# A change to a kernel

A Trainium2 kernel in raw Bass. Each change is traced through the code before it is run; then its result is given, and at the end why.

## The inputs

From the reference program:

~~~python
D_MODEL = 1024
BATCH = 1
SEQ = 1024
DEPTH = 1
DEC_BATCH = 1
DEC_SEQ = 512
PAST_LEN = 128
D_MIX = D_MODEL
D_RWKV = D_MIX // 2
RWKV_HEAD = 64
RWKV_HEADS = D_RWKV // RWKV_HEAD
D_HGRN = D_MIX - D_RWKV
HGRN_HEAD = 128
HGRN_HEADS = D_HGRN // HGRN_HEAD
DECAY_LORA = 64
AAA_LORA = 64
GATE_LORA = 128
HGRN_CHUNK = 32
N_GROUPS = 4
EXPERTS_PER_GROUP = 8
N_EXPERTS = N_GROUPS * EXPERTS_PER_GROUP
TOP_K_IN_GROUP = 2
D_EXPERT = 512
MOE_BLOCK = 128
NORM_EPS = 1e-6
HGRN_NORM_EPS = 1e-5
LNX_EPS = RWKV_HEAD * 1e-5
C_R = 0
C_K = C_R + D_RWKV
C_V = C_K + D_RWKV
C_WD = C_V + D_RWKV
C_AD = C_WD + 2 * DECAY_LORA
C_GD = C_AD + 2 * AAA_LORA
C_RWKV_END = C_GD + GATE_LORA
C_Q = C_RWKV_END
C_F = C_Q + D_HGRN
C_I = C_F + 2 * D_HGRN
C_G = C_I + D_HGRN
D_IN = C_G + D_HGRN
kernel_name = "hymba_rwkv7_hgrn2_hmoe_encoder"
~~~

The reference program's inputs, by name, type and shape:

~~~text
x_prompt: float32 [1, 1024, 1024]
x_sample: float32 [1, 512, 1024]
norm1_w: float32 [1, 1024]
w_in: float32 [1, 1024, 4480]
mu_shift: float32 [1, 1920]
rwkv_w0: float32 [1, 2, 512]
rwkv_w2: float32 [1, 2, 64, 512]
rwkv_a0: float32 [1, 2, 512]
rwkv_a2: float32 [1, 2, 64, 512]
rwkv_g2: float32 [1, 128, 512]
rwkv_k_k: float32 [1, 512]
rwkv_k_a: float32 [1, 512]
rwkv_r_k: float32 [1, 8, 64]
rwkv_lnx_w: float32 [1, 512]
rwkv_lnx_b: float32 [1, 512]
hgrn_lb: float32 [2, 2, 512]
hgrn_gnorm_w: float32 [1, 128]
w_out: float32 [1, 1024, 1024]
norm2_w: float32 [1, 1024]
router_group_w: float32 [1, 1024, 4]
router_group_b: float32 [1, 4]
router_expert_w: float32 [1, 1024, 32]
router_expert_b: float32 [1, 32]
moe_w_gate: float32 [1, 32, 1024, 512]
moe_w_up: float32 [1, 32, 1024, 512]
moe_w_down: float32 [1, 32, 512, 1024]
final_norm_w: float32 [1024]
~~~

## The kernel

This version passes the check below. Parts that the changes do not touch are left out, as marked.

~~~python
from contextlib import ExitStack
import numpy as np
import concourse.bass as bass
from concourse import mybir
F32 = mybir.dt.float32
I32 = mybir.dt.int32
U32 = mybir.dt.uint32
ALU = mybir.AluOpType
ACT = mybir.ActivationFunctionType
AX_X = mybir.AxisListType.X
P = 128
D = 1024
# ... lines 13 to 15 left out
SPAN = 512
SPANS = T // SPAN
TILES = T // P
CH = 32
CHUNKS = T // CH
DR = 512
RH = 64
PAIRS = DR // P
# ... lines 24 to 36 left out
GATED = 2
COLS = [(h, q) for h in range(PAIRS) for q in range(4)] + [(h, 4) for h in range(GATED, PAIRS)]
TILES_P = SEQ_P // P
def mirror(t):
    return TILES_P - 1 - t if t < TILES_P else TILES_P + TILES - 1 - t
FINISHED = [t for c in range(TILES) for t in sorted({c, mirror(c)}) if max(t, mirror(t)) == c]
# ... lines 43 to 48 left out
    last = SEQ_P // CH - 1
    return last - c if c <= last else last + CHUNKS - c
WAY = (slice(None), slice(None, None, -1))
class Marks:
    def __init__(self, sem, names, base=0):
        self.sem, self.names, self.base, self.k = sem, names.split(), base, 0
    def inc(self, name):
        assert self.names[self.k] == name, (self.names[self.k], name)
        self.k = (self.k + 1) % len(self.names)
        return self.sem, 1
    def ago(self, name, step, back):
        return None if isinstance(step, int) and step < back else self.at(name, step - back)
    def at(self, name, step):
        return self.sem, step * len(self.names) + (self.base + self.names.index(name) + 1)
# ... lines 63 to 69 left out
    def full(self, key):
        return (self.made, self.use[key] + 1) if key in self.use else None
    def done(self, key):
        return (self.read, self.use[key] + 1) if key in self.use else None
class Kernel:
    def __init__(self, nc, args, outs, upto):
        self.nc, self.a, self.outs, self.upto = nc, args, outs, upto
        self.ctx = ExitStack()
        self.spent = []
    def sem(self, name):
        handle = self.nc.alloc_semaphore(name)
        self.spent.append(handle)
        return handle
# ... lines 83 to 122 left out
            self.unit = sb("unit", [P, NBLK + 4], I32)
# ... lines 124 to 153 left out
    def scan_tiles(self, sb, stage):
        G, NC = 2 * PAIRS, P // CH
# ... lines 156 to 158 left out
    def first_chunk(self, top):
        G = 2 * PAIRS
# ... lines 161 to 163 left out
    def x1_of(self, t):
        return self.y[:, :, t * P:(t + 1) * P]
# ... lines 166 to 170 left out
    def waits(self, eng, *waits):
        for w in waits:
            if w is not None:
                eng.wait_ge(*w)
# ... lines 175 to 206 left out
    def norm_and_project_rwkv(self):
# ... lines 208 to 210 left out
        at = [s * SPAN if s < SEQ_P // SPAN else s * SPAN + 2 for s in range(SPANS)]
        W = T + 2
        with ExitStack() as ctx:
            sb = lambda n, s, dt=F32: ctx.enter_context(nc.sbuf_tensor(n, s, dt))
            psum = lambda n: ctx.enter_context(nc.psum_tensor(n, [P, SPAN], F32))
# ... lines 216 to 225 left out
            RING, RING_S = 6, 4
# ... lines 227 to 240 left out
            four = ctx.enter_context(nc.psum_tensor("r_four", [P, 4, SPAN], F32))
# ... lines 242 to 245 left out
            ss, rs, nw = sb("n_ss", [P, TILES]), sb("n_rs", [P, TILES]), sb("n_w", [P, KT])
# ... lines 247 to 290 left out
            with nc.Block() as block:
# ... lines 292 to 398 left out
                def _(eng):
# ... lines 400 to 406 left out
                    def proj(g, q, only=range(SPANS)):
                        for s in only:
                            k = place(g, q, s)
                            if g == 0 and q == 0:
                                self.waits(eng, dve_t.at("turned", (s + 1) * SPAN // P - 1))
                            waits = [(w_loaded[q], g * 16 + 16)] if s == 0 else []
                            if k >= 3:
                                waits.append(act_ev.at(f"e{k - 3}", g))
                            elif g:
                                waits.append(act_ev.at(f"e{k + 6}", g - 1))
                            if waits:
                                self.hold_pe(eng, *waits)
                            for c in range(KT):
                                last = nc.tensor.matmul(pp[k % SPANS][:], wcol[q][:, c], self.hT[:, c, s * SPAN:(s + 1) * SPAN],
                                                        start=c == 0, stop=c == KT - 1)
                            last.then_inc(*pe_proj.inc(f"p{k}"))
                    def norm(v):
                        if v < NORMS:
                            self.waits(eng, act_norm.at("sq", v), dve_norm.ago("kk", v, 1))
                            for i in range(SPAN // P):
                                last = nc.tensor.matmul(pn[:, 2 * i:2 * i + 2], ksq[:, i * P:(i + 1) * P],
                                                        self.headsum[:, 0:P:RH], start=True, stop=True)
                            last.then_inc(*pe_norm.inc("ss"))
# ... lines 430 to 482 left out
                    def hgrn(n):
                        self.waits(eng, (self.h_w_loaded[0], 16), act_gate.at("gate", 3 + n))
                        for c in range(KT):
                            last = nc.tensor.matmul(pp[n][:], wcol[2][:, c], self.hT[:, c, n * SPAN:(n + 1) * SPAN],
                                                    start=c == 0, stop=c == KT - 1)
                        last.then_inc(self.h_units, 1)
                    def first():
                        for t in range(4):
                            turn_x(t)
                        for s in range(SPANS):
                            for q in range(3):
                                proj(0, q, (s,))
                                for t in range(2 * place(0, q, s) + 4, min(2 * place(0, q, s) + 6, TILES)):
                                    turn_x(t)
# ... lines 497 to 504 stand in the diff
                        for s in range(SPANS):
# ... lines 506 to 518 left out
                def _(eng):
# ... lines 520 to 532 left out
                    def evac(g, q, only=range(SPANS)):
                        for s in only:
                            k = place(g, q, s)
                            eng.wait_ge(*pe_proj.at(f"p{k}", g))
                            if s == 0 and g:
                                eng.wait_ge(*dve_mix.at(f"mixed{q}", g - 1))
                            nc.scalar.activation(raw[q][:, at[s] + 1:at[s] + 1 + SPAN], pp[k % SPANS][:], ACT.Copy
                                                 ).then_inc(*act_ev.inc(f"e{k}"))
# ... lines 541 to 619 left out
                    evac(1, 0)
                    evac(1, 1)
# ... lines 622 to 629 stand in the diff
                            aux(j, s, 3 * j + s == 0)
# ... lines 631 to 663 left out
                def _(eng):
# ... lines 665 to 712 left out
                    def norm_kk(v):
                        if v < NORMS:
                            j, s = divmod(v, SPANS)
                            self.waits(eng, pe_norm.at("turned", v), pool_aux.at("b1", v - SPANS) if v >= SPANS else None)
                            nc.vector.scalar_tensor_tensor(kk[:, s * SPAN:(s + 1) * SPAN],
                                                           mixed[(j + 1) % 2][0][:, at[s]:at[s] + SPAN], k_k[:, j:j + 1],
                                                           pn[:], ALU.mult, ALU.mult).then_inc(*dve_norm.inc("kk"))
# ... lines 720 to 769 left out
                    mix(1, 0, 1)
# ... lines 771 to 778 stand in the diff
                        for s in range(SPANS):
# ... lines 780 to 784 left out
    def mix_rwkv_project_hgrn(self, spent):
        nc = self.nc
        a_in = self.a
        G = 2 * PAIRS
        M = G // 2
        RING = 4
# ... lines 791 to 797 left out
        with ExitStack() as ctx:
            sb = lambda n, s, dt=F32: ctx.enter_context(nc.sbuf_tensor(n, s, dt))
            psum = lambda n, s: ctx.enter_context(nc.psum_tensor("m_ps_" + n, s, F32))
# ... lines 801 to 859 left out
            kq_stored, v_stored, g_stored, dc_stored = ([self.sem(f"h_{n}_stored{u}") for u in range(2)]
                                                        for n in ("kq", "v", "g", "dc"))
            pe_h = Marks(self.h_units, "unit")
# ... lines 863 to 868 stand in the diff
            dve_q = Marks(self.sem("h_dve_q"), "Q0 K0 Q1 K1 Q2 K2")
            FILLED = 3 + 5 * (P // CH) + 3
# ... lines 871 to 897 left out
            with nc.Block() as block:
# ... lines 899 to 918 left out
                def _(sp):
# ... lines 920 to 941 left out
                    def store_o(c):
                        self.waits(sp, act_c.at("O", c))
                        for d in range(2):
                            chunks = slice(c - 3, c + 1), slice(step_of(c), step_of(c - 3) + 1)
                            by_pos = self.ytok[d].rearrange("(c t) (pos n) -> t pos c n", t=CH, pos=2)[:, :, chunks[d]]
                            for pos in range(2):
                                sp.dma_start(by_pos[:, pos, WAY[d]], oacc[c // 4 % 2][quad[2 * pos + d]].rearrange(
                                    "t c w n -> t c (w n)")).then_inc(out_stored, 16)
# ... lines 950 to 999 left out
# ... lines 1000 to 1012 stand in the diff
                    units = [(d, i, w, c) for d in range(2) for i in range(2) for w in range(2) for c in range(2)]
                    by_turn = [(i, d, w, c) for i in range(2) for d in range(2) for w in range(2) for c in range(2)]
                    def project(it, lo, hi):
                        for p in range(sent(it, lo), sent(it, hi)):
# ... lines 1017 to 1029 left out
                            if c == 3 and COLS[ki][1] == 1:
                                self.waits(eng, act_h.at("unit", place(ki, si)))
                                for i in range(SPAN // P):
                                    last = nc.tensor.transpose(pp[1 - n % 2][:, i * P:(i + 1) * P],
# ... lines 1034 to 1042 stand in the diff
                            r, g = heads[c ^ w], 4 * d + 2 * i + w
                            last = nc.tensor.matmul(ps_s[heads[c], w, 2 * d + i], kb[a % 2][r, g], ar[a % RING][r, g],
                                                    start=True, stop=True)
                        last.then_inc(*pe_s.inc("S"))
                    def power(ps, u, i):
                        for j in range(PAIRS):
                            for q in quad:
# ... lines 1050 to 1054 left out
                                else:
                                    last = nc.tensor.matmul(ps[q, j, CH:2 * CH], pw[u][q, j], px[u][q, j, CH:],
# ... lines 1057 to 1062 stand in the diff
                                           for k in range(2)]:
# ... lines 1064 to 1124 left out
                def _(eng):
                    with nc.allow_non_contiguous_dma(reason="small weights, channel-major"):
                        for i, dst in ((0, lb0), (1, lb1)):
# ... lines 1128 to 1137 stand in the diff
                    def unit(k, s, turned):
                        h, q = COLS[k]
                        self.waits(eng, pe_h.at("unit", place(k, s, turned)))
                        src = pp[(SPANS * k + s) % 2][:]
                        if q == 0:
                            nc.scalar.activation(iraw[s][:], src, ACT.Copy).then_inc(*act_h.inc("unit"))
                        elif turned:
                            self.waits(eng, (v_stored[s % 2], 16 * 5 * (h * (2 - s % 2) + s // 2)))
                            nc.scalar.activation(vst[s % 2][:], src, ACT.Copy).then_inc(*act_h.inc("unit"))
                        elif q == 1:
                            self.waits(eng, dve_q.at(f"Q{s}", 2 * h - 1) if h else None)
                            nc.scalar.activation(qs[:, span(s)], src, ACT.Silu).then_inc(*act_h.inc("unit"))
                        elif q == 4:
                            self.waits(eng, (g_stored[s % 2], 16 * ((h - GATED) * (2 - s % 2) + s // 2)))
                            nc.scalar.activation(gst[s % 2][:], src, ACT.Silu).then_inc(*act_h.inc("unit"))
                        else:
                            m = 2 * h + q - 2
                            self.waits(eng, act_e.at(f"ek{s}", m - 2) if m >= 2 else None)
                            nc.scalar.activation(fl[m % 2][:, span(s)], src, ACT.Sigmoid).then_inc(*act_h.inc("unit"))
# ... lines 1157 to 1163 left out
                    def exps(m, s):
                        d, u = m % 2, (3 * m + s) % 2
                        self.waits(eng, dve_s.at(f"clamp{s}", m), (kq_stored[u], 16 * ((3 * m + s) // 2)))
                        rel = split(fl[m % 2][:, span(s)])
                        nc.scalar.activation(kqst[u][:, 1, WAY[d]], rel, ACT.Exp).then_inc(*act_e.inc(f"eq{s}"))
                        nc.scalar.activation(kqst[u][:, 0, WAY[d]], rel, ACT.Exp, scale=-1.0).then_inc(*act_e.inc(f"ek{s}"))
# ... lines 1170 to 1177 stand in the diff
                            self.waits(eng, pe_c.at("R", c))
                            nc.scalar.activation(rs[:].rearrange("p (i w) v -> p w i v", w=2), ps_ru, ACT.Copy
# ... lines 1180 to 1369 left out
    def routing_tiles(self, sb):
        NT = 2
# ... lines 1372 to 1378 left out
        self.cleared = self.sem("q_cleared")
# ... lines 1380 to 1383 left out
        self.elg, self.rest, self.cand = (sb("q_" + n, [P, NT, EG]) for n in ("elg", "rest", "cand"))
# ... lines 1385 to 1387 left out
        self.before = [sb(f"q_before{u}", [P, NT, NE]) for u in range(2)]
# ... lines 1389 to 1403 left out
        wide = lambda ap, n: ap.unsqueeze(2).broadcast_to((P, NT, n))
# ... lines 1405 to 1478 left out
        v.tensor_scalar(self.inv[:], self.e2[:], 1.0, None, ALU.add).then_inc(*dve.inc("add"))
# ... lines 1480 to 1505 left out
    def mix_hgrn_project_out(self):
        nc = self.nc
        a = self.a
        G = 2 * PAIRS
        NC = P // CH
        KY = 2 * PAIRS
        EPS_R, EPS_H, EPS_2 = RH * 1e-5, 1e-5, 1e-6
        ITEMS = PAIRS * SPANS
        UNITS = ITEMS + TILES
        LAST_PAIR = TILES // 2 - 1
        RING_B, RING_G, RING_X = 2, 2, 3
        EARLY = 6
        with ExitStack() as ctx:
            sb = lambda n, s, dt=F32: ctx.enter_context(nc.sbuf_tensor(n, s, dt))
            psum = lambda n, s: ctx.enter_context(nc.psum_tensor("o_ps_" + n, s, F32))
# ... lines 1521 to 1578 left out
            act_sq = Marks(self.sem("o_act_sq"), "sq")
            act_root = Marks(self.sem("o_act_root"), "root")
            dve_inv = Marks(self.sem("o_dve_inv"), "inv")
            dve_var = Marks(self.sem("o_dve_var"), "sumsq var")
# ... lines 1583 to 1591 stand in the diff
            is_r = lambda k: k < ITEMS
            span = lambda s: slice(s * SPAN, (s + 1) * SPAN)
            tile = lambda t: slice(t * P, (t + 1) * P)
            hgrn = lambda t: y[:, PAIRS:, tile(t)]
            gated_h = lambda n: bank_x.done(("wide", ITEMS + n))
# ... lines 1597 to 1604 left out
            def goes_to(c, d):
                t = mirror(c) if d else c
                return t, t < mirror(t) if d else t > mirror(t)
# ... lines 1608 to 1613 stand in the diff
            FIRST_OUT = [TILES_P, mirror(TILES_P), TILES_P + 1, mirror(TILES_P + 1)]
            def upper(n):
# ... lines 1616 to 1681 stand in the diff
                def run(name, *args):
# ... lines 1683 to 1712 stand in the diff
                    gap(c - 1, budget)
                    run("out", c, 0)
# ... lines 1715 to 1720 left out
                    if c + 2 < TILES:
                        run("prep", c + 2)
# ... lines 1723 to 1728 stand in the diff
            schedule(turn_k=lambda c, d: bank_k.claim(("t", c, d)), grow=lambda c, d: bank_k.claim(("kv", c, d)),
                     out=lambda c, d: bank_o.claim(("o", c, d)),
                     n_wide=lambda k: bank_x.claim(("wide", k)), turn=lambda n, h: bank_x.claim(("turn", n, h)),
                     routed=lambda n: bank_y.claim(("logits", n)),
                     rank=lambda g: bank_y.claim(("rank", g)))
            with nc.Block() as block:
# ... lines 1735 to 1767 left out
                        nc.gpsimd.tensor_tensor(rwkv(n), rwkv(n), by_k(x[:, 0:SPAN]), ALU.add).then_inc(*pool_x.inc("low"))
                        nc.gpsimd.tensor_tensor(upper(n), upper(n), by_k(x[:, SPAN:]), ALU.add).then_inc(*pool_x.inc("high"))
                    schedule(r_sum=r_sum, r_add=r_add, place=lambda g: self.scatter(pool, g))
                @block.sync
                def _(sp):
# ... lines 1773 to 1789 left out
                    def load_g(k):
# ... lines 1791 to 1793 left out
                        if is_r(k):
                            self.waits(sp, dve_r.ago("gated", k, RING_G))
                            for dst, src_of in ((bv, self.bonusv), (gt, self.rgate)):
                                sp.dma_start(by_k(dst[u][:]), src_of[:, :, tile(FINISHED[k])].rearrange("j p t -> p j t")
                                             ).then_inc(g_loaded[u], 16)
# ... lines 1799 to 1804 stand in the diff
                    def load_x(n):
                        if n < TILES:
                            u = n % RING_X
                            if n >= EARLY:
                                self.waits(sp, bank_x.full(("turn", n - RING_X, 1)), (h2_stored[u], n // RING_X * 16))
# ... lines 1810 to 1816 left out
                    def x1(n):
                        t = FINISHED[n]
                        self.waits(sp, dve_x.at("x1", n))
                        for r in (t, TILES) if n == 0 else (t,):
                            sp.dma_start(self.total[r * P:(r + 1) * P].rearrange("p (k n) -> p k n", k=KY), self.x1_of(t)
                                         ).then_inc(total_stored, 16)
# ... lines 1823 to 1878 left out
                def _(eng):
# ... lines 1880 to 1927 left out
                    def r_half(n, h):
                        if n == 0 and h == 1:
                            eng.wait_ge(wout_loaded[0], 16 * PAIRS)
                        self.waits(eng, dve_r.at("gated", n), act_r.ago(f"half{h}", n, 1))
                        for k in range(PAIRS):
                            last = nc.tensor.matmul(ps_out[:, h * SPAN:(h + 1) * SPAN], y[:, k, tile(FINISHED[n])],
                                                    wout[:, k, h * SPAN:(h + 1) * SPAN], start=k == 0, stop=k == PAIRS - 1)
# ... lines 1935 to 1949 stand in the diff
# ... lines 1950 to 1953 left out
                    def routed(n):
# ... lines 1955 to 1965 left out
                def _(eng):
# ... lines 1967 to 1975 left out
                    def n_sq(k):
                        self.waits(eng, dve_var.ago("sumsq", k, 2))
                        if is_r(k):
                            self.waits(eng, pool_sum.at("sum", k))
                            nc.scalar.activation(by_k(sq[k % 2][:]), rwkv(k), ACT.Square).then_inc(*act_sq.inc("sq"))
                        else:
# ... lines 1982 to 1988 stand in the diff
                    def n_wide(k):
                        if is_r(k):
                            self.waits(eng, bank_x.full(("wide", k)), (scales_loaded, 16 * 3))
# ... lines 1992 to 1999 left out
                    def x1(n):
                        self.waits(eng, dve_x.at("x1", n))
                        if n < RING_X:
                            self.waits(eng, pool_x.at("high", n + RING_X))
                        elif n < EARLY:
# ... lines 2005 to 2017 stand in the diff
                    nc.vector.memset(ps_s[:], 0.0).then_inc(cleared, 1)
                    nc.vector.memset(state[1], 0.0).then_inc(cleared, 1)
                    by_chunk = lambda ap: ap.rearrange("p g (n t) -> p g n t", t=CH)
                    def count():
                        self.waits(eng, self.index.at("made", 0))
                        nc.vector.tensor_copy(self.below[:], self.count_i[:]).then_inc(*self.index.inc("count"))
# ... lines 2024 to 2029 left out
# ... lines 2030 to 2045 stand in the diff
                                                decay[:, :, c * NC + 1:c * NC + 2].broadcast_to((P, G, CH)), ALU.mult
                                                ).then_inc(*dve_s.inc("k1"))
                        nc.vector.tensor_tensor(by_chunk(k2(c)), by_chunk(k[:, :, 0:2 * CH]),
                                                to2[:, :, c].unsqueeze(3).broadcast_to((P, G, 2, CH)), ALU.mult
                                                ).then_inc(*dve_s.inc("k2"))
# ... lines 2051 to 2058 stand in the diff
                            eng.wait_ge(filled, FILLED)
                        self.waits(eng, pe_s.at("S", c), bank_o.full(("o", c - 2, 1)))
# ... lines 2061 to 2074 left out
                    def out(c, d):
                        t, second = goes_to(c, d)
                        if second:
                            self.waits(eng, bank_o.full(("o", c, d)), bank_o.done(("o", mirror(c), 1 - d)))
                            nc.vector.tensor_tensor(hgrn(t), hgrn(t), ps_o[:], ALU.add).then_inc(bank_o.read, 1)
# ... lines 2080 to 2086 stand in the diff
                        nc.vector.tensor_scalar(r, r, 1.0 / width, small, ALU.mult, ALU.add).then_inc(*dve_var.inc("var"))
                    def n_inv(k):
# ... lines 2089 to 2107 left out
                        nc.vector.tensor_tensor(rwkv(k), rwkv(k), by_k(gt[u][:]), ALU.mult).then_inc(*dve_r.inc("gated"))
                    def n_wide(k):
                        if not is_r(k):
                            u, rows = k % RING_G, hgrn(FINISHED[k - ITEMS])
                            self.waits(eng, bank_x.full(("wide", k)), (scales_loaded, 16 * 3),
# ... lines 2113 to 2129 stand in the diff
                                                ).then_inc(*dve_t.inc("meansq"))
                    def h2n(n):
# ... lines 2132 to 2140 left out
                    def choose(g, part):
                        if part == 0:
                            self.waits(eng, bank_y.done(("logits", 2 * g + 1)))
# ... lines 2144 to 2151 stand in the diff
        NJ = (T - 1) // P
        with ExitStack() as ctx:
            sb = lambda n, s, dt=F32: ctx.enter_context(nc.sbuf_tensor("q_" + n, s, dt))
            part_i, even_i, limit_i = sb("part_i", [P, 1], I32), sb("even_i", [P, NBLK // 2], I32), sb("limit_i", [P, NJ], I32)
            part, even, limit = sb("part", [P, 1]), sb("even", [P, NBLK // 2]), sb("limit", [P, NJ])
# ... lines 2157 to 2159 left out
            which, begun_at, unit_f, rounds_f = (sb(n, [P, 1]) for n in ("which", "begun_at", "unit_f", "rounds_f"))
            begun = sb("begun", [P, NBLK // 2])
# ... lines 2162 to 2210 left out
                    v.tensor_copy(part[:], part_i[:]).then_inc(*dve.inc("part"))
# ... lines 2212 to 2228 left out
                    v.tensor_reduce(which[:], past[:], AX_X, ALU.add).then_inc(*dve.inc("which"))
# ... lines 2230 to 2236 left out
                    v.tensor_scalar(which[:], which[:], float(NE - 1), None, ALU.min).then_inc(*dve.inc("last"))
# ... lines 2238 to 2243 left out
                    v.tensor_scalar(begun[:], even[:], end[:, NE - 1:NE], None, ALU.is_lt).then_inc(*dve.inc("begun"))
# ... lines 2245 to 2281 left out
    def experts_and_final_norm(self):
        nc = self.nc
        with ExitStack() as ctx:
            sb = lambda n, s, dt=F32: ctx.enter_context(nc.sbuf_tensor("e_" + n, s, dt))
            psum = lambda n, w: ctx.enter_context(nc.psum_tensor("e_ps_" + n, [P, w], F32))
# ... lines 2287 to 2419 left out
                    def late(b, u, half):
                        self.hold_pe(eng, dve.at("hid", b), y_act(b - 1), y_dve(b - 1), (self.wd_loaded[u], half * 16 + 16))
                        for n in range(2):
                            for q in range(KD):
                                last = nc.tensor.matmul(ps_y[:, n * 512:(n + 1) * 512], hid[u][:, q * P:(q + 1) * P],
                                                        wd[u][:, q, n * 512:(n + 1) * 512],
                                                        start=q == 0, stop=q == KD - 1)
                        return last
# ... lines 2428 to 2528 left out
    arrays, args = {}, {}
# ... lines 2530 to 2532 left out
        args[name] = nc.dram_tensor(f"in_{name}_dram", arr.shape, mybir.dt.from_np(arr.dtype),
                                    kind="ExternalInput").ap()
# ... lines 2535 to 2538 left out
~~~

## The check

Each version is built for the chip and then run in the instruction-level simulator with its race detector on. The run must end, and the outputs must be finite and agree with the reference within bounds. A version can fail by a data race, a semaphore race, a deadlock, NaN or inf, wrong values, a read of memory that it has not written, or a refusal by the build. The simulator fills memory that was never written with NaN and refuses most reads of bytes that still belong to an earlier tile. The race detector takes semaphore waits and drains, with what follows from them, as order. Queue order serves between TensorE's matmuls and transposes, except in the row-tile case below; on another engine it does not order a compute instruction's write after an earlier compute instruction's read, whatever the distance. It also counts as data races, when nothing orders them, two engines on one PSUM bank and 32-partition quadrant, reads included; two matmuls from different row tiles of one tiling mode into one bank and quadrant; and two Pool instructions in which different Q7 cores both read or both write the same 16 partitions, the cores being counted from each operand's start partition. A wait on an engine's compute instruction covers its earlier compute instructions. Most reads of SBUF or PSUM bytes last written under another tensor's name are refused, padding included.

## Change 1, to the kernel above

~~~diff
--- before.py
+++ after.py
@@ -497,8 +497,9 @@
                         proj(1, 0)
                         proj(1, 1)
                         norm(0)
-                        proj(1, 2)
+                        proj(1, 2, (0, 1))
                         spread(0)
+                        proj(1, 2, (2,))
                         norm(1)
                     first()
                     for j in range(PAIRS):
@@ -622,8 +623,9 @@
                     norm_sq(0)
                     norm_root(0)
                     norm_wide(0)
-                    evac(1, 2)
+                    evac(1, 2, (0, 1))
                     norm_sq(1)
+                    evac(1, 2, (2,))
                     norm_root(1)
                     for j in range(PAIRS):
                         for s in range(SPANS):
@@ -771,8 +773,8 @@
                     mix(1, 1, 1)
                     norm_max(0)
                     norm_inv(0)
+                    norm_kk(0)
                     mix(1, 2, 1)
-                    norm_kk(0)
                     norm_max(1)
                     norm_inv(1)
                     for j in range(PAIRS):
@@ -863,6 +865,7 @@
             act_h = Marks(self.sem("h_act"), "unit")
             act_ln = Marks(self.sem("h_act_ln"), "ln0 ln1 ln2")
             act_e = Marks(self.sem("h_act_exp"), "eq0 ek0 eq1 ek1 eq2 ek2 dc")
+            self.gates_stored = [(g_stored[u], 16 * (2 - u) * (PAIRS - GATED)) for u in range(2)]
             dve_k = Marks(self.sem("h_dve_k"), "k0 k1 k2")
             dve_s = Marks(self.sem("h_dve_scan"), " ".join(
                 f"scan{s} rel{s} head{s} tail{s} clamp{s}" for s in range(3)) + " join")
@@ -1000,13 +1003,12 @@
                     for i in range(2):
                         sp.dma_start(kq_first[:, i], self.kq.rearrange("d j two p t -> p two (d j) t")[:, i, :, 0:P]
                                      ).then_inc(self.kq_loaded[0], 16)
+                    store_o(CHUNKS - 1)
                     for k, s, turned in done_in(CHUNKS + 1, 0, RATE):
                         store_unit(k, s, turned)
-                    store_o(CHUNKS - 1)
                     sp.wait_ge(out_stored, 16 * 4 * CHUNKS // 4)
                     for u in range(2):
                         sp.wait_ge(v_stored[u], 16 * 5 * (2 - u) * PAIRS)
-                        sp.wait_ge(g_stored[u], 16 * (2 - u) * (PAIRS - GATED))
                 @block.tensor
                 def _(eng):
                     heads = [slice(RH * h, RH * h + RH) for h in range(2)]
@@ -1034,9 +1036,8 @@
                                                                iraw[si][:, i * P:(i + 1) * P], self.ident[:])
                                 last.then_inc(*pe_h.inc("unit"))
                     def scores(a):
-                        if a == 0:
-                            eng.wait_ge(cleared, 1 + 2 * RING)
-                            eng.wait_ge(filled, FILLED)
+                        if a < RING:
+                            eng.wait_ge(cleared, 2 * a + 2)
                         self.waits(eng, (kb_loaded[a % 2], (a // 2 + 1) * 16), (ar_loaded[a % RING], (a // RING + 1) * 16),
                                    dve_a.ago("mask1", a, 1), act_a.ago("T0", a, 1))
                         for d, i, w, c in units:
@@ -1057,6 +1058,8 @@
                                                             start=True, stop=True)
                         return last
                     def right(c):
+                        if c == 0:
+                            eng.wait_ge(filled, FILLED)
                         self.waits(eng, dve_c.ago("state", c, 1), act_c.ago("O", c, 1),
                                    (v_loaded[c % 2], (c // 2 + 1) * V_LOADS), dve_a.at("mask1", c))
                         for i, w, d, k in [(i, w, d, k) for i in range(2) for w in range(2) for d in range(2)
@@ -1128,10 +1131,11 @@
                             for d in range(2):
                                 eng.dma_start(dst[:, d], a_in["hgrn_lb"][d, i].rearrange("(t p) -> p t", p=P)
                                              ).then_inc(params, 16)
+                    for s in range(2):
+                        nc.scalar.activation(iraw[s][:], pp[s][:], ACT.Copy).then_inc(*act_h.inc("unit"))
                     eng.wait_ge(setup, 1)
                     nc.scalar.activation(lb[:], lb0[:], ACT.Sigmoid).then_inc(setup, 1)
                     eng.wait_ge(setup, 4)
-                    eng.wait_ge(cleared, 1 + 2 * RING)
                     def rows(a, w):
                         nc.scalar.activation(kbt[a % RING][:, w::2], ps_s[:, w, :, 2 * CH:], ACT.Copy
                                              ).then_inc(*act_a.inc(f"T{w}"))
@@ -1170,8 +1174,6 @@
                     def decays(m):
                         self.waits(eng, dve_s.at("join", m), (dc_stored[m % 2], 16 * (m // 2)))
                         nc.scalar.activation(dc[m % 2][:], head[m % 2][:], ACT.Exp).then_inc(*act_e.inc("dc"))
-                    for s in range(2):
-                        unit(0, s, False)
                     for c, has_a, has_b, has_c in steps():
                         it, a = c + 2, c + 2
                         if has_c:
@@ -1583,9 +1585,9 @@
             dve_norm = Marks(self.sem("o_dve_norm"), "even odd")
             dve_r = Marks(self.sem("o_dve_rwkv"), "bonus gated")
             dve_wide = Marks(self.sem("o_dve_hgrn_wide"), "wide")
-            pe_out = Marks(self.sem("o_pe_out"), "out")
+            pe_out = Marks(self.sem("o_pe_out"), "low out")
             act_t = Marks(self.sem("o_act_t"), "sq root")
-            dve_x = Marks(self.sem("o_dve_x1"), "x1")
+            dve_x = Marks(self.sem("o_dve_x1"), "low x1")
             dve_t = Marks(self.sem("o_dve_t"), "meansq inv h2")
             bank_k, bank_o, bank_x, bank_y = (Bank(self.sem(f"o_{n}_made"), self.sem(f"o_{n}_read")) for n in "koxy")
             FILLED = 1 + 2 * NC + 2 * (NC - 1)
@@ -1608,6 +1610,10 @@
             def chunk(n, d):
                 first = (NC - 1 - n if d else n) * CH
                 return slice(first, first + CH)
+            def spread_of(k):
+                if k < 0:
+                    return None
+                return dve_norm.at("odd", k) if is_r(k) else dve_wide.at("wide", k - ITEMS)
             def summed(t):
                 c = max(t, mirror(t))
                 return bank_o.done(("o", c, int(t != c)))
@@ -1616,66 +1622,61 @@
                 return hgrn(FIRST_OUT[n]) if n < 4 else by_k(spare[n - 4][:])
             def fillers():
                 out = []
+                ready = lambda n: max(FINISHED[n], mirror(FINISHED[n]))
+                def r(name, k, cost=0.0, *more):
+                    if 0 <= k < (EARLY if name in ("r_half", "r_evict", "r_add", "r_load") else ITEMS):
+                        out.append((name, (k,) + more, cost, -1))
+                def h(name, n, cost=0.0, *more):
+                    if 0 <= n < TILES:
+                        k = ITEMS + n if name in ("n_sq", "n_ss", "n_root", "n_inv", "n_wide") else n
+                        out.append((name, (k,) + more, cost, ready(n)))
+                def route(name, n, lag, *more):
+                    g = (n - lag) // 2 - 1
+                    if (n - lag) % 2 == 0 and 0 <= g < LAST_PAIR:
+                        out.append((name, (g,) + more, 0.4 if name == "rank" else 0, ready(2 * g + 1)))
                 for i in range(ITEMS + 5):
-                    if 0 <= i - 6 < EARLY:
-                        out.append(("r_evict", (i - 6, 0), 0, -1))
-                    if 0 <= i - 7 < EARLY:
-                        out.append(("r_add", (i - 7,), 0, -1))
-                    if 0 <= i - 8 < EARLY:
-                        out.append(("r_load", (i - 8,), 0, -1))
-                    if 0 <= i - 5 < EARLY:
-                        out.append(("r_half", (i - 5, 1), 3.5, -1))
-                    for name, k, cost in (("r_sum", i + 1, 0), ("n_inv", i - 2, 0), ("r_next", i, 1.0), ("n_sq", i, 0),
-                                          ("n_ss", i - 1, 0.9), ("n_wide", i - 3, 1.1), ("r_gate", i - 4, 0)):
-                        if 0 <= k < ITEMS:
-                            out.append((name, (k,), cost, -1))
-                    if 0 <= i - 5 < EARLY:
-                        out.append(("r_evict", (i - 5, 1), 0, -1))
-                        out.append(("r_half", (i - 5, 0), 3.5, -1))
-                ready = lambda n: max(FINISHED[n], mirror(FINISHED[n])) if n < TILES else 0
-                def norm(name, n, cost=0.0):
-                    if n < TILES:
-                        out.append((name, (ITEMS + n,), cost, ready(n)))
-                def late(name, n, cost, *more):
-                    if 0 <= n < TILES:
-                        out.append((name, (n,) + more, cost, 0))
-                def route(name, n, *more):
-                    g = (n - 1) // 2 - 1
-                    if n % 2 and 0 <= g < LAST_PAIR:
-                        out.append((name, (g,) + more, 0.4 if name == "rank" else 0, 0))
-                norm("n_sq", 0)
-                norm("n_ss", 0)
-                norm("n_inv", 0)
-                norm("n_wide", 0, 1.1)
-                for n in range(TILES + 1):
-                    norm("n_sq", n + 1)
-                    late("h2n", n - 1, 0)
+                    m = (i - 5) // 2 if i % 2 else -1
+                    r("r_sum", i + 1)
+                    r("n_sq", i)
+                    r("n_ss", i - 1)
+                    r("n_wide", i - 3, 1.1)
+                    r("n_root", i - 1)
+                    r("r_half", m, 3.5, 1)
+                    r("n_inv", i - 2)
+                    r("r_next", i, 1.0)
+                    r("r_gate", i - 4)
+                    r("r_evict", m, 0, 1)
+                    r("r_half", m, 3.5, 0)
+                    r("r_evict", m, 0, 0)
+                    r("r_add", m)
+                    r("r_load", m)
+                for n in range(-2, TILES + 3):
+                    h("n_inv", n + 1)
+                    h("turn", n - 2, 1.1, 0)
+                    route("rank", n, 3)
                     if n >= EARLY:
-                        late("half", n, 3.5, 0, 0)
-                    norm("n_ss", n + 1)
-                    route("choose", n, 0)
-                    late("turn", n - 1, 1.1, 0)
-                    if n == TILES:
-                        route("place", n - 1)
-                    norm("n_inv", n + 1)
-                    late("half", n, 3.5, 0, 1)
-                    norm("n_wide", n + 1, 1.1)
-                    route("choose", n, 1)
+                        h("half", n, 3.5, 0, 0)
+                    h("msq", n - 1)
+                    h("m_root", n - 1)
+                    h("n_sq", n + 2)
+                    route("choose", n, 2, 1)
+                    h("half", n, 3.5, 0, 1)
+                    h("turn", n - 2, 1.1, 1)
+                    h("h2n", n - 1)
+                    route("place", n, 3)
+                    h("x1_half", n, 0, 0)
+                    h("n_ss", n + 2, 9.0 if n in (-1, TILES_P - 1) else 0)
                     if n >= EARLY:
-                        late("half", n, 3.5, 1, 0)
-                    route("choose", n, 2)
-                    if n < TILES - 1:
-                        route("weigh", n)
-                    late("turn", n - 1, 1.1, 1)
-                    late("half", n, 3.5, 1, 1)
-                    late("x1", n, 0)
-                    late("routed", n - 1, 1.7)
-                    route("rank", n)
-                    late("msq", n, 0)
-                    if n < TILES - 1:
-                        route("place", n)
-                    else:
-                        route("weigh", n)
+                        h("half", n, 3.5, 1, 0)
+                    h("n_wide", n + 1, 1.1)
+                    h("n_root", n + 2)
+                    route("choose", n, 2, 2)
+                    route("weigh", n, 2)
+                    h("half", n, 3.5, 1, 1)
+                    h("x1_half", n, 0, 1)
+                    h("x1", n)
+                    h("routed", n - 2, 1.7)
+                    route("choose", n, 1, 0)
                 return out
             def schedule(**do):
                 rest = fillers()
@@ -1683,30 +1684,31 @@
                     if name in do:
                         do[name](*args)
                 def gap(c, budget):
-                    while rest and budget > 0 and rest[0][3] <= c:
-                        name, args, cost, _ = rest.pop(0)
+                    while budget > 0:
+                        at = next((i for i, item in enumerate(rest) if item[3] <= max(c, TILES_P - 1)), None)
+                        if at is None or rest[at][3] > c:
+                            break
+                        name, args, cost, _ = rest.pop(at)
                         run(name, *args)
                         budget -= cost
                 run("r_sum", 0)
-                run("prep", 0)
+                run("prep_q", 0)
+                run("turn_k", 0, 0)
                 run("scores", 0)
-                gap(-1, 1.0)
-                run("turn_k", 0, 0)
+                run("grow", 0, 0)
+                run("turn_k", 0, 1)
+                run("grow", 0, 1)
                 run("prep", 1)
                 gap(-1, 1.0)
-                run("grow", 0, 0)
-                gap(-1, 1.0)
-                run("turn_k", 0, 1)
-                gap(-1, 1.0)
-                run("grow", 0, 1)
+                run("prep_q", 1)
                 run("count")
                 for c in range(TILES):
                     more = c + 1 < TILES
                     if TILES_P <= c < TILES_P + 2:
-                        while ("x1", (2 * (c - TILES_P) + 1,), 0, 0) in rest:
-                            name, args, _, _ = rest.pop(0)
-                            run(name, *args)
-                    budget = 2.0 if c < TILES_P // 2 + 1 else 6.0
+                        n = 2 * (c - TILES_P) + 1
+                        while any(item[0] == "x1" and item[1][0] <= n for item in rest):
+                            gap(c - 1, 0.01)
+                    budget = 1.0 if c < TILES_P // 2 + 1 else 2.0
                     if more:
                         run("scores", c + 1)
                         run("turn_k", c + 1, 0)
@@ -1723,6 +1725,8 @@
                     gap(c - 1, budget)
                     if more:
                         run("grow", c + 1, 1)
+                    if c + 2 < TILES:
+                        run("prep_q", c + 2)
                     gap(c, budget)
                 run("scanned")
                 gap(TILES, 1e9)
@@ -1799,6 +1803,8 @@
                         else:
                             t = FINISHED[k - ITEMS]
                             back = k - RING_G
+                            if k == ITEMS:
+                                self.waits(sp, *self.gates_stored)
                             self.waits(sp, dve_r.at("gated", back) if is_r(back) else gated_h(back - ITEMS))
                             sp.dma_start(by_k(gt[u][:]), self.hgate[:, :, tile(t)].rearrange("j p t -> p j t")
                                          ).then_inc(g_loaded[u], 16)
@@ -1935,15 +1941,17 @@
                         last.then_inc(*pe_r.inc(f"half{h}"))
                     def half(n, h, part):
                         begun = PAIRS if n < EARLY else 0
-                        if h == 0 and part == (n < EARLY):
-                            if n == 0:
+                        if part == (n < EARLY):
+                            if n == 0 and h == 0:
                                 self.waits(eng, (wout_loaded[1], 16 * PAIRS), act_r.at("half0", EARLY - 1))
-                            self.waits(eng, dve_r.at("gated", n), gated_h(n), dve_x.ago("x1", n, 1))
+                            self.waits(eng, dve_r.at("gated", n), dve_x.ago("x1" if h else "low", n, 1))
+                        if part:
+                            self.waits(eng, gated_h(n))
                         for k in range(part * PAIRS, (part + 1) * PAIRS):
                             last = nc.tensor.matmul(ps_out[:, h * SPAN:(h + 1) * SPAN], y[:, k, tile(FINISHED[n])],
                                                     wout[:, k, h * SPAN:(h + 1) * SPAN], start=k == begun, stop=k == KY - 1)
-                        if h and part:
-                            last.then_inc(*pe_out.inc("out"))
+                        if part:
+                            last.then_inc(*pe_out.inc("out" if h else "low"))
                     def turn(n, h):
                         self.waits(eng, dve_t.at("h2", n), bank_x.free(("turn", n, h)))
                         for i in range(PAIRS):
@@ -1982,7 +1990,7 @@
                             t = FINISHED[k - ITEMS]
                             self.waits(eng, summed(t))
                             nc.scalar.activation(by_k(sq[k % 2][:]), hgrn(t), ACT.Square).then_inc(*act_sq.inc("sq"))
-                    def n_ss(k):
+                    def n_root(k):
                         r = var[k % 2][:, 0:2 * PAIRS if is_r(k) else PAIRS]
                         self.waits(eng, dve_var.at("var", k))
                         nc.scalar.activation(r, r, ACT.Sqrt).then_inc(*act_root.inc("root"))
@@ -2005,13 +2013,13 @@
                             self.waits(eng, bank_x.full(("turn", n - RING_X, 1)), (h2_stored[n % RING_X], n // RING_X * 16))
                         nc.scalar.activation(by_k(work[n % RING_X][:]), self.x1_of(FINISHED[n]), ACT.Square,
                                              accum_out=ss[:, n:n + 1]).then_inc(*act_t.inc("sq"))
-                    def msq(n):
+                    def m_root(n):
                         self.waits(eng, dve_t.at("meansq", n))
                         nc.scalar.activation(rq[:, n:n + 1], rq[:, n:n + 1], ACT.Sqrt).then_inc(*act_t.inc("root"))
                     def turn(n, h):
                         self.waits(eng, bank_x.full(("turn", n, h)), bank_y.full(("logits", n - 1)))
                         nc.scalar.activation(h2T[:, h * SPAN:(h + 1) * SPAN], ps_x[:], ACT.Copy).then_inc(bank_x.read, 1)
-                    schedule(turn_k=turn_k, out=out, n_sq=n_sq, n_ss=n_ss, n_wide=n_wide, r_evict=r_evict, x1=x1, msq=msq, turn=turn,
+                    schedule(turn_k=turn_k, out=out, n_sq=n_sq, n_root=n_root, n_wide=n_wide, r_evict=r_evict, x1=x1, m_root=m_root, turn=turn,
                              weigh=lambda g: self.weigh(eng, g))
                 @block.vector
                 def _(eng):
@@ -2030,16 +2038,6 @@
                         nc.vector.memset(self.before[0][:, 0], 0.0).then_inc(*self.index.inc("none"))
                     def prep(c):
                         u = c % 2
-                        def scale_q():
-                            for d in range(2):
-                                g = by_dir(d)
-                                last = nc.vector.tensor_tensor(
-                                    by_chunk(qs[u][:, g])[:, :, WAY[d]], by_chunk(kq(c)[:, 1][:, g]),
-                                    upto[:, g, c].unsqueeze(3).broadcast_to((P, PAIRS, NC, CH)), ALU.mult)
-                            last.then_inc(*dve_s.inc("q"))
-                        if c == 0:
-                            scale_q()
-                            return
                         self.waits(eng, (kq_loaded[u], (c // 2 + 1) * 32), bank_k.full(("t", c - 2, 1)))
                         k = kq(c)[:, 0]
                         nc.vector.tensor_tensor(k1[u][:], k[:, :, 0:CH],
@@ -2051,8 +2049,15 @@
                         nc.vector.tensor_tensor(by_chunk(k3(c)), by_chunk(k),
                                                 to3[:, :, c].unsqueeze(3).broadcast_to((P, G, NC, CH)), ALU.mult
                                                 ).then_inc(*dve_s.inc("k3"))
-                        self.waits(eng, bank_o.full(("o", c - 2, 1)))
-                        scale_q()
+                    def prep_q(c):
+                        u = c % 2
+                        self.waits(eng, (kq_loaded[u], (c // 2 + 1) * 32) if c else None, bank_o.full(("o", c - 2, 1)))
+                        for d in range(2):
+                            g = by_dir(d)
+                            last = nc.vector.tensor_tensor(
+                                by_chunk(qs[u][:, g])[:, :, WAY[d]], by_chunk(kq(c)[:, 1][:, g]),
+                                upto[:, g, c].unsqueeze(3).broadcast_to((P, PAIRS, NC, CH)), ALU.mult)
+                        last.then_inc(*dve_s.inc("q"))
                     def scores(c):
                         u = c % 2
                         if c == 0:
@@ -2080,7 +2085,7 @@
                     def n_ss(k):
                         width, small = (RH, EPS_R) if is_r(k) else (P, EPS_H)
                         r = var[k % 2][:, 0:SPAN // width]
-                        self.waits(eng, act_sq.at("sq", k))
+                        self.waits(eng, act_sq.at("sq", k), spread_of(k - 2))
                         nc.vector.tensor_reduce(r, sq[k % 2][:].rearrange("p (h n) -> p h n", n=width), AX_X, ALU.add
                                                 ).then_inc(*dve_var.inc("sumsq"))
                         self.waits(eng, dve_var.at("sumsq", k))
@@ -2113,17 +2118,17 @@
                                        (g_loaded[u], 32 * ITEMS // RING_G + 16 * ((k - ITEMS) // RING_G + 1)))
                             nc.vector.scalar_tensor_tensor(rows, by_k(ps_x[:]), gn[:], by_k(gt[u][:]), ALU.mult, ALU.mult
                                                            ).then_inc(bank_x.read, 1)
-                    def x1(n):
-                        u = n % RING_X
+                    def x1_half(n, h):
+                        u, t = n % RING_X, FINISHED[n]
                         if n < EARLY:
-                            self.waits(eng, pe_out.at("out", n), pool_x.at("high", n))
-                            nc.vector.tensor_tensor(rwkv(n), by_k(ps_out[:, 0:SPAN]), rwkv(n), ALU.add)
-                            nc.vector.tensor_tensor(hgrn(FINISHED[n]), by_k(ps_out[:, SPAN:]), upper(n), ALU.add
-                                                    ).then_inc(*dve_x.inc("x1"))
-                            return
-                        self.waits(eng, pe_out.at("out", n), (x_loaded[u], (n // RING_X + 1) * 16))
-                        nc.vector.tensor_tensor(self.x1_of(FINISHED[n]), by_k(ps_out[:]), by_k(work[u][:]), ALU.add
-                                                ).then_inc(*dve_x.inc("x1"))
+                            begun = (rwkv(n), upper(n))
+                            self.waits(eng, pool_x.at("high", n))
+                        else:
+                            begun = (by_k(work[u][:, 0:SPAN]), by_k(work[u][:, SPAN:]))
+                            self.waits(eng, (x_loaded[u], (n // RING_X + 1) * 16))
+                        self.waits(eng, pe_out.at("out" if h else "low", n))
+                        nc.vector.tensor_tensor(hgrn(t) if h else rwkv(n), by_k(ps_out[:, h * SPAN:(h + 1) * SPAN]), begun[h],
+                                                ALU.add).then_inc(*dve_x.inc("x1" if h else "low"))
                     def msq(n):
                         self.waits(eng, act_t.at("sq", n))
                         nc.vector.tensor_scalar(rq[:, n:n + 1], ss[:, n:n + 1], 1.0 / D, EPS_2, ALU.mult, ALU.add
@@ -2144,8 +2149,8 @@
                         self.choose(eng, g, part)
                     def place(g):
                         self.place(eng, g, ps_y, bank_y.full(("rank", g)), (bank_y.read, 1), bank_y.done(("rank", g)))
-                    schedule(prep=prep, count=count, scores=scores, grow=grow, out=out, n_ss=n_ss, n_inv=n_inv,
-                             n_wide=n_wide, r_gate=r_gate, x1=x1, msq=msq, h2n=h2n, routed=routed, choose=choose, place=place)
+                    schedule(prep=prep, prep_q=prep_q, count=count, scores=scores, grow=grow, out=out, n_ss=n_ss, n_inv=n_inv,
+                             n_wide=n_wide, r_gate=r_gate, x1_half=x1_half, msq=msq, h2n=h2n, routed=routed, choose=choose, place=place)
     def route(self):
         nc = self.nc
         G = TILES // 2 - 1
~~~

### Trace

1. The hunks, in order.
- Phase 1, PE: `proj(1, 2)` is split around `spread(0)`. ACT: `evac(1, 2)` is split around `norm_sq(1)`. DVE: `norm_kk(0)` moves before `mix(1, 2, 1)`. These touch `pp`, `pn`, `raw` and `mixed`.
- Mix phase: `self.gates_stored` is new. The SP end-of-phase wait on `g_stored` goes, and `store_o(CHUNKS - 1)` moves up.
- Mix phase, PE: the `cleared` wait becomes `2 * a + 2` for a < 4, and `filled` moves to `right(0)`. ACT: the `cleared` wait goes, and the first two `iraw` copies move ahead of `setup`, without `unit`'s wait on `pe_h`.
- Last phase, marks: `pe_out` becomes `"low out"` and `dve_x` becomes `"low x1"`. `spread_of` is new.
- Last phase, order: the fillers and `schedule` are rewritten.
- Last phase, SP: `load_g` waits `gates_stored` at k == ITEMS.
- Last phase, engine functions: `half` signals per half; `n_root`, `m_root`, `prep_q` and `x1_half` are split out; `n_ss` gets another wait.

2. Phase 1: can the split stall? The new PE order is `norm(0)`, p6, p7, `spread(0)`, p8, `norm(1)`, taking group 1 as three banks per q. p6 and p7 wait e3 and e4 of group 1, which ACT gives in `evac(1, 1)`, ahead of everything moved. `norm_kk(0)` waits "turned" 0, which presumably comes from `spread(0)`. `norm(1)` waits "sq" 1 and kk 0, and both now come no later than before. The mark orders e6 e7 e8 and p6 p7 p8 hold. The bodies of `spread`, `norm_sq` and `mix` are left out; the printed waits show no cycle.

3. Mix phase counts. `gates_stored` for u = 0 is 16·2·2 = 64, and for u = 1 it is 32. Spans 0 and 2 use slot 0 and span 1 uses slot 1, with columns h = 2, 3, so these match the stores. `scores` waits 2, 4, 6, 8 of the nine `cleared` increments. Which instruction gives which lies in left-out lines.

4. Mix phase, ACT copies. `hgrn(n)` of phase 1 writes `pp[n]` and increments `h_units`; the old `unit(0, s, False)` waited on that count. The new `nc.scalar.activation(iraw[s][:], pp[s][:], ACT.Copy)` has no such wait, so its order rests on the boundary between the blocks, which is not printed. The `act_h` increments are still the first two "unit" steps. This stays open, not a finding.

5. Mix phase, late gate stores. The SP no longer waits for the reads of `gst` before the phase's `ExitStack` closes. Whether a tensor of the last phase lands on those bytes cannot be formed from the printed lines. The reload of `self.hgate` is held by `self.waits(sp, *self.gates_stored)` at k == ITEMS, the first hgate load. Later hgate loads follow on the same SP sequencer, so DRAM is covered provided the semaphores are not cleared between; that clear is not printed.

6. Last phase, mark order. T = 1024 + 512 = 1536, so TILES = 12, TILES_P = 8 and EARLY = 6. For n = 0..5 the list gives `half(n,0,1)`, `half(n,1,1)`, which is "low" then "out". For n = 6..11 it gives `half(n,0,0)`, `half(n,0,1)` → "low", `half(n,1,0)`, `half(n,1,1)` → "out". `x1_half(n,0)` increments "low" and `x1_half(n,1)` increments "x1". The Marks assertion is content.

7. Last phase, `ps_out`. `half(n,0,·)` waits `dve_x` "low" of n−1 and `half(n,1,·)` waits "x1" of n−1. The low half of `ps_out` is columns 0..511 fp32, one 2 KiB bank; the high half is the next bank. DVE reading the low bank while PE fills the high one is therefore not a bank conflict.

8. Last phase, does splitting `x1` overwrite an operand that PE still needs? The matmuls read `y[:, k, tile(FINISHED[n])]` for k in part·4..part·4+3, and they do so for each output half h. For h = 1 the whole contraction over k is read again.
- Early trip, n = 0: `half(0,0,1)` reads k = 4..7 and signals "low" 0. `x1_half(0,0)` writes `rwkv(0)`, which is k = 0..3. `half(0,1,1)` reads only k = 4..7, because the k = 0..3 products went through `r_half`. `x1_half(0,1)` writes `hgrn(t)` after "out" 0, once both halves have been read. The early tiles are clean.
- First late trip, n = 6: PE issues `half(6,0,0)` on k = 0..3 and `half(6,0,1)` on k = 4..7, and the last matmul increments "low". `half(6,1,0)` then reads k = 0..3 again, from `y[:, 0:4, tile(FINISHED[6])]`.
- DVE, n = 6: `x1_half(6,0)` takes `begun` from `work[0]`, waits `x_loaded[0]` ≥ 48 and `pe_out.at("low", 6)`, then writes `rwkv(n)`.

9. Is `rwkv(6)` really the memory that PE reads? `r_half(n, ·)` reads `y[:, k, tile(FINISHED[n])]`, k = 0..3, after "gated" n, and `r_gate` writes `rwkv(k)` with that same mark. The SP's `x1` stores `self.x1_of(t)`, which is `self.y[:, :, tile t]`, and the removed early path filled that from `rwkv(n)` and `hgrn(FINISHED[n])`. So `rwkv(6)` is exactly `y[:, 0:4, tile(FINISHED[6])]`.

10. Does anything order the read before the write? PE's second-half matmuls come after the one that carries "low", so the wait on "low" 6 says nothing about them. `half(6,1,0)` waits only "gated" 6 and `dve_x` "x1" 5, both earlier than the write. `x_loaded` comes from `load_x`, which waits on `bank_x` and `h2_stored`, not on this half. In the filler list `x1_half(n,0)` even stands before `half(n,1,0)`. The removed `x1(n)` waited `pe_out.at("out", n)`, after both halves. PE and DVE run independently, as the Trainium skill's "Trainium Architecture — The Big Picture" states of the engines, so only a semaphore could order these two, and none does. The same pair recurs for n = 7..11. Had DVE gone first, columns 512..1023 would also be computed from x1 rows in place of the gated RWKV rows.

11. Remaining places.
- `n_ss(k)` waits the spread of k−2. For HGRN items `n_wide(n)` stands one trip earlier than `n_ss(n+2)`. For RWKV items "odd" is produced in left-out lines; if `n_inv` gives it, `n_inv(k-2)` stands one trip earlier too.
- `prep_q(c)` carries its own `kq_loaded` wait for c ≥ 1 and its own `bank_o` wait for c ≥ 2. At c = 0 it has none, as in the old path.
- `n_root` and `m_root` only move the position of the ACT square roots.

12. Weighing. The write of `rwkv(n)` against PE's read in `half(n,1,0)`, for n = 6..11, is unordered on every schedule, from printed lines alone. The `gst` and `pp` questions are only possible, and would be data races as well. The printed waits show no certain deadlock before tile 6. The forecast is a data race in SBUF on `y`, with wrong values as its consequence.

Verdict before the run: it fails with a data race (chance of passing: 5 in 100).

### Result

The version failed with a data race.

~~~text
RaceCondition: Single-core race (core 0)
WRITE(y) without proper synchronization with prior op READ(y) which is PE instruction #11679, but this WRITE is only synchronized with PE instructions through #11674.
Prior Instruction I-19785 :  PE Matmult wait:S[o_dve_x1]>=12 out=[dt.float32@o_ps_out_set+512:[[1024, 128], [1, 512]]] in=[dt.float32@o_wout_set+512:[[8192, 128], [1, 512]], dt.float32@y_set:[[12288, 128], [1, 128]]] start_tensor_calc=True stop_tensor_calc=False tile_size=(128, 128) tile_position=(0, 0) 
Current Instruction I-21424 : DVE TensorTensor wait:S[o_pe_out]>=13 out=[dt.float32@y_set:[[12288, 128], [1536, 4], [1, 128]]] in=[dt.float32@o_ps_out_set:[[1024, 128], [1, 512]], dt.float32@o_x0_set:[[1024, 128], [1, 512]]] op=AluOpType.add  update:S[o_dve_x1]++1
~~~

## Trying a fix

Step 10 found it, with n = 6: `S[o_pe_out]>=13` is "low" 6; READ #11679 on PE, waiting `S[o_dve_x1]>=12` ("x1" 5), is the first matmul of `half(6,1,0)`, beyond the covered #11674. Issuing that half before the "low" matmul orders it and keeps the split.

~~~diff
--- before.py
+++ after.py
@@ -1657,4 +1657,5 @@
                     if n >= EARLY:
                         h("half", n, 3.5, 0, 0)
+                        h("half", n, 3.5, 1, 0)
                     h("msq", n - 1)
                     h("m_root", n - 1)
@@ -1667,6 +1668,4 @@
                     h("x1_half", n, 0, 0)
                     h("n_ss", n + 2, 9.0 if n in (-1, TILES_P - 1) else 0)
-                    if n >= EARLY:
-                        h("half", n, 3.5, 1, 0)
                     h("n_wide", n + 1, 1.1)
                     h("n_root", n + 2)
~~~

Both reads of k = 0..3 now precede the matmul that signals "low", and `half(n,1,1)` reads only k = 4..7, so the early write is ordered for n = 6..11. The two accumulations stay in separate banks, and the moved wait on "x1" n−1 belongs to the preceding trip. The budget shift moves some scan work between fillers; a deadlock or a later race hidden by this message is the remaining risk. Chance of passing: 77 in 100.

The patched version passed the check.

The pass bears out the cause: with `half(n,1,0)` issued first, "low" covers every read of k = 0..3. It does not prove the open `pp` and `gst` questions, and the patched version was not run on a chip. The patch cures the fault and keeps both marks. For late tiles it gives up some overlap: `half(n,0,1)` now stands behind the wait on "x1" n−1, and only `half(n,1,1)` follows "low".

## Why change 1 failed

The deciding rule is in the check's text: a wait on an engine's compute instruction covers that one and its earlier compute instructions, not later ones. Before the change the single "out" mark, given after both output halves, protected these rows.

A chip would be exposed too: the Trainium skill's "Trainium Architecture — The Big Picture" calls unsynchronised access to the same memory a real hazard. No version was run on a chip, so wrong numbers there were not seen.

The trace in hindsight. Step 10 decided it, with steps 8 and 9 naming the operand; these three hold.

Step 2 rested on `place`, `spread` and `norm_sq`, step 3 on which instruction gives which increment, step 4 on the block boundary, step 5 on where the last phase's tensors land and whether semaphores are cleared, and step 11 on who gives "odd" and "wide". Step 11 treated `n_wide(n)` as the giver of "wide", but the printed DVE `n_wide` increments only `bank_x.read`; the increment of "wide" is not among the printed lines. The patched version keeps all those changes and moves one filler entry, so the doubts about `gst` and the `pp` copies drew no objection from the check. That settles nothing about a chip.

To carry over. When one completion mark is split into two so that a consumer may overwrite an operand in place sooner, list every instruction that still reads that operand and check that each is ordered before the overwrite: either it is a compute instruction issued on the signalling engine no later than the compute instruction that gives the earlier mark, or another wait or a drain orders it.
